# A change to a kernel

A Trainium2 kernel in raw Bass. Each change is traced through the code before it is run; then its result is given, and at the end why.

## The inputs

From the reference program:

~~~python
D_MODEL = 2048
BATCH = 1
SEQ = 256
DEPTH = 1
DEC_BATCH = 8
DEC_SEQ = 1
PAST_LEN = 2048
PAGE_SIZE = 128
HEAD_DIM = 128
H_DN = 8
H_MOBA = 8
W_DN = H_DN * HEAD_DIM
W_MOBA = H_MOBA * HEAD_DIM
W_MIX = W_DN + W_MOBA
CONV_W = 4
CONV_CH = 3 * W_DN
DN_CHUNK = 64
MOBA_BLOCK = 256
MOBA_TOPK = 3
MOBA_Q_CHUNK = 16
N_BUCKETS = 32
MAX_DISTANCE = 128
N_MEM = 256
H_X = 4
W_X = H_X * HEAD_DIM
D_FF = -(-(8 * D_MODEL) // (3 * 256)) * 256
ALPHA = (2 * DEPTH) ** 0.25
BETA_INIT = (8 * DEPTH) ** -0.25
LN_EPS = 1e-5
RMS_EPS = 1e-6
L2_EPS = 1e-6
OFF_ZA = 3 * W_DN
OFF_BA = 4 * W_DN
OFF_AA = OFF_BA + H_DN
OFF_QB = OFF_AA + H_DN
OFF_KB = OFF_QB + W_MOBA
OFF_VB = OFF_KB + W_MOBA
W_IN_COLS = OFF_VB + W_MOBA
kernel_name = 'hybrid_gdn_moba_decoder_step'
~~~

The reference program's inputs, by name, type and shape:

~~~text
x_prompt: float32 [1, 256, 2048]
x_sample: float32 [8, 1, 2048]
cache_k: float32 [1, 160, 128, 8, 128]
cache_v: float32 [1, 160, 128, 8, 128]
cache_mem_k: float32 [1, 8, 256, 4, 128]
cache_mem_v: float32 [1, 8, 256, 4, 128]
state_dn: float32 [1, 8, 8, 128, 128]
state_conv: float32 [1, 8, 3, 3072]
page_table: int32 [8, 16]
mem_prompt: float32 [1, 256, 2048]
w_in: float32 [1, 2048, 7184]
dn_conv_w: float32 [1, 4, 3072]
dn_a_log: float32 [1, 8]
dn_dt_bias: float32 [1, 8]
dn_norm_w: float32 [1, 128]
w_out: float32 [1, 2048, 2048]
rel_bias: float32 [32, 8]
x_wq: float32 [1, 2048, 512]
x_wkv: float32 [1, 2048, 1024]
x_wo: float32 [1, 512, 2048]
ffn_w1: float32 [1, 2048, 11264]
ffn_w2: float32 [1, 5632, 2048]
ln_g: float32 [1, 3, 2048]
ln_b: float32 [1, 3, 2048]
~~~

## The kernel

This version passes the check below. Parts that the changes do not touch are left out, as marked.

~~~python
from contextlib import ExitStack
import math
import numpy as np
import concourse.bass as bass
from concourse import mybir
F32 = mybir.dt.float32
F32R = mybir.dt.float32r
I32 = mybir.dt.int32
U32 = mybir.dt.uint32
ACT = mybir.ActivationFunctionType
ALU = mybir.AluOpType
AXX = mybir.AxisListType.X
ds = bass.ds
P = 128
D_MODEL = 2048
KC = D_MODEL // P
SEQ = 256
NSAMP = 8
T = SEQ + NSAMP
H = 8
HX = 4
# ... lines 22 to 30 left out
ALPHA = 2.0 ** 0.25
SCALE = P ** -0.5
LN_EPS, RMS_EPS, L2_EPS = 1e-5, 1e-6, 1e-6
NEG = -1e30
LEVELS = 7
CONV_ROWS = NSAMP * (CONV_W - 1) * 24
PARTS = 4
K_RING = 8
# ... lines 39 to 45 stand in the diff
    _at += _width
C_COLS = _at
def shape_constants():
    c = np.zeros((P, C_COLS), np.float32)
    def part(name):
        a, w = _C[name]
        return c[:, a:a + w]
    part("eye8")[:] = np.eye(8).reshape(1, 64)
# ... lines 54 to 60 stand in the diff
    for n in range(LEVELS):
        b = 1 << n
        s, t = r[:, None], r[None, :]
        part("levels")[:, n * P:(n + 1) * P] = (s // (2 * b) == t // (2 * b)) & ((t // b) % 2 == 1) & ((s // b) % 2 == 0)
    def bucket(d):
        d = np.maximum(d, 0)
        ratio = np.log(np.maximum(d, 16).astype(np.float32) / np.float32(16)) / np.float32(math.log(8))
        large = np.minimum(16 + (ratio.astype(np.float32) * np.float32(16)).astype(np.int32), 31)
        return np.where(d < 16, d, large)
    m = np.arange(OHW)
# ... lines 71 to 76 stand in the diff
        part("own_row")[b, b * H:(b + 1) * H] = 1.0
    part("iota")[:] = np.arange(8)[None]
    return c
class Steps:
    def __init__(self, sem, names, start=0):
        self.sem, self.start = sem, start
        self.n = len(names)
        self.order = {name: j + 1 for j, name in enumerate(names)}
        assert len(self.order) == self.n, names
    def at(self, name, i=0):
        return i * self.n + (self.start + self.order[name])
    def begin(self, i):
        return i * self.n + self.start
def wait(eng, steps, name, i=0):
    eng.wait_ge(steps.sem, steps.at(name, i))
def build(nc, a, o):
    ctx = ExitStack()
    with ctx:
        def sb(name, shape, dt=F32, stack=ctx):
            return stack.enter_context(nc.sbuf_tensor(name, shape, dt))
        def sem(name):
            return ctx.enter_context(nc.semaphore(name))
        def steps(name, names, start=0):
            return Steps(sem(name), names, start)
        gr_scratch = nc.dram_tensor("gr_scratch", (H, OHW), F32).ap()
# ... lines 102 to 104 left out
        def const(name, rows=P):
            at, w = _C[name]
            return C[0:rows, at:at + w]
        ident, ones = const("ident"), const("ones")
# ... lines 109 to 118 left out
        qb = sb("qb", [P, H, T], stack=mix)
        kv = sb("kv", [P, 2 * H, T], stack=mix)
# ... lines 121 to 141 left out
        kv_flat = kv[:].rearrange("p a n -> p (a n)")
        at = 0
        def small(width, rows_=P):
            nonlocal at
            at += width
            return kv_flat[0:rows_, at - width:at]
# ... lines 148 to 158 left out
        gr = small(OHW, 8)
# ... lines 160 to 162 left out
        assert at <= 8 * T
# ... lines 164 to 170 left out
        astat = sb("astat", [P, 3, 2], stack=mix)
# ... lines 172 to 176 left out
        def two(index):
            at = 9 * 4 * P + index * 2 * P
# ... lines 179 to 182 left out
        def span(room, at, width, rows_=P):
# ... lines 184 to 196 left out
        so = span(C, LEVELS_AT + 576, 64).rearrange("p (h b) -> p h b", h=H)
# ... lines 198 to 202 left out
        ATT = 5 * V_SLOT
        slope = span(kring_flat, ATT, 512).rearrange("p (s n) -> p s n", s=2)
        att_p = span(kring_flat, ATT + 512, 384)
# ... lines 206 to 223 left out
        def state_half(b, half):
            room_, at = s_rooms[b][half]
# ... lines 226 to 245 left out
        at = 0
        def room(width, rows_=P):
            nonlocal at
            at += width
            return spare[0:rows_, at - width:at]
# ... lines 251 to 257 left out
        assert at <= C_COLS - _C["levels"][0]
# ... lines 259 to 273 left out
        M = ctx.enter_context(nc.psum_tensor("M", [P, 6, 512], F32))
# ... lines 275 to 305 left out
                      [f"{n}{l}" for l in lv[1:-1] for n in ("t1_", "y_", "x_")] +
                      [f"t1_{LEVELS - 1}", f"y_{LEVELS - 1}", "y_end", "sdec", "sf", "ow"])
        b_mask = steps("b_mask", ["tg"] + [f"cm{l}" for l in lv])
        e_pe = steps("e_pe", ["own", "pt", "pown"])
        e_act = steps("e_act", ["exp", "pt"])
        e_dve = steps("e_dve", ["prod", "last"] + [f"c{n}" for n in range(BLOCKS)] +
                      ["own", "max", "rsum", "norm", "diag", "pown", "pv"])
        e_pool = steps("e_pool", ["zp", "zk"])
# ... lines 314 to 320 stand in the diff
        v_used, v_spread = sem("v_used"), sem("v_spread")
        d_state = [sem(f"d_state{s}") for s in range(2)]
        g_pe = steps("g_pe", ["kq", "rows0", "rows1", "turn"])
        g_act = steps("g_act", ["r0", "r1"])
        g_dve = steps("g_dve", ["kqp", "clear", "a", "k", "zk", "qk", "gq", "zq", "v0", "v1", "keep", "r0", "r1", "so"])
        w_pe = steps("w_pe", ["turn"])
        w_act = steps("w_act", ["rows"])
        w_dve = steps("w_dve", ["rows", "out"])
# ... lines 329 to 341 left out
        LN_PARTS = [slice(0, 2), slice(2, 4), slice(4, 8), slice(8, 12), slice(12, 14), slice(14, 16)]
# ... lines 343 to 353 left out
        x_dve = steps("x_dve", ["qz", "mx", "smx", "rc", "src", "spn", "pn", "xpz", "mv", "ol", "row2", "row3", "sol"])
# ... lines 355 to 370 left out
        A_, B_, C_, D_ = 2, 3, 4, 5
# ... lines 372 to 392 left out
        def upper(act, turn, u, nk=KC):
            act.wait_ge(raw_full[u % 2], turn * 32 + 16 * (u // 2 + 1))
            act.wait_ge(mm_done, turn * 4 + (u + 1))
            nc.scalar.copy(wh[:, u % 2, 0:nk], raw[:, u % 2, 0:nk]).then_inc(hi_done, 1)
# ... lines 397 to 405 left out
        def products(pe, out, s, w_at, x_hi, x_lo, nk, before=lambda k: None, after=lambda k: None, done=None, order=(),
                     read=None, read_at=()):
# ... lines 408 to 466 left out
        def load_values(eng, kind, group, heads):
            b, half = divmod(group, 2)
            at = (b * H + heads[0]) * 6
# ... lines 470 to 614 left out
        def _(pool):
            nc.gpsimd.memset(ab, 0.0).then_inc(s_pool.sem, 1)
            wait(pool, s_pool, "ab0")
            nc.gpsimd.memset(relb[32:33], NEG).then_inc(s_pool.sem, 1)
# ... lines 619 to 625 left out
            def keep_edge(i):
                pool.wait_ge(psum_free, 4 * (turn + i) + 5)
                nc.gpsimd.tensor_copy(edge[:, i:i + 17:8], pj[:, i:i + 17:8, SEQ - 3:T]).then_inc(a_pool.sem, 1)
# ... lines 629 to 635 left out
                nc.gpsimd.tensor_tensor(tg, over(const("tri")), g_hc[:, 2 * p:2 * p + 2].rearrange("p h c -> p (h c)")
                                        .unsqueeze(2).to_broadcast([P, 4, P]), ALU.mult).then_inc(b_mask.sem, 1)
# ... lines 638 to 656 left out
            pool.dma_start(o["kv"][:, 0:8], kv[:, 0:8]).then_inc(e_out, 16)
# ... lines 658 to 674 left out
            pool.dma_start(o["kv"][:, 8:16], kv[:, 8:16]).then_inc(e_out, 16)
# ... lines 676 to 690 left out
            def load_state(b):
                s = b % 2
                pool.dma_start(state[:, s], a["state_dn"][0, b].rearrange("h d e -> d h e")).then_inc(h_in[s], 16)
                pool.dma_start(ub[:, s].rearrange("p h n -> p (h n)"),
                               bass.AP(u_scratch.tensor, b * H * P, [[0, P], [1, H * P]])).then_inc(h_ub[s], 16)
# ... lines 696 to 708 left out
        def _(act):
# ... lines 710 to 716 left out
            for g in range(PARTS):
                part = slice(per * g, per * (g + 1))
                act.wait_ge(d_x[g], 16)
                nc.scalar.copy(xh[:, part], x_in[:, part]).then_inc(s_act.sem, 1)
                act.wait_ge(d_w[g] if g < PARTS - 1 else raw_full[0], 16)
                nc.scalar.copy(wh[:, 0, part], raw[:, 0, part]).then_inc(s_act.sem, 1)
                act.wait_ge(d_v[g] if g < PARTS - 1 else raw_full[1], 16)
                nc.scalar.copy(wh[:, 1, part], raw[:, 1, part]).then_inc(s_act.sem, 1)
            act.sem_inc(hi_done, 2)
            turn, n = STAGES["q"]
            def scaled(u):
                unit_done(act, turn, u)
                nc.scalar.mul(qb[:, u], psum_g[:, u % 2, 0:T], SCALE).then_inc(psum_free, 1)
# ... lines 730 to 735 left out
            nc.scalar.copy(wh[:, 0, 0:2 * per], raw[:, 0, 0:2 * per]).then_inc(s_act.sem, 1)
            act.wait_ge(d_y[2], 16)
            act.wait_ge(raw_full[0], 32)
            nc.scalar.copy(wh[:, 0, 2 * per:], raw[:, 0, 2 * per:]).then_inc(hi_done, 1)
# ... lines 740 to 742 left out
            nc.scalar.copy(abt, M[:, 0, 0:T]).then_inc(s_act.sem, 1)
# ... lines 744 to 749 left out
            nc.scalar.activation(y2, y3, ACT.Exp).then_inc(s_act.sem, 1)
            wait(act, s_act, "exp")
            nc.scalar.activation(y2, y2, ACT.Ln, bias=1.0).then_inc(s_act.sem, 1)
            act.wait_ge(d_small, 64)
            nc.scalar.activation(a_log, a_log, ACT.Exp).then_inc(s_act.sem, 1)
# ... lines 755 to 760 left out
            nc.scalar.activation(bdec[:], by_head(0), ACT.Exp).then_inc(s_act.sem, 1)
            nc.scalar.activation(dtot[:], by_head(16), ACT.Exp).then_inc(s_act.sem, 1)
            wait(act, s_dve, "tot")
            nc.scalar.activation(kdec[:], kdec[:], ACT.Exp).then_inc(s_act.sem, 1)
            nc.scalar.activation(sdec[:].rearrange("p b h -> p (b h)"), M[:, 2, 32:96], ACT.Exp).then_inc(s_act.sem, 1)
            nc.scalar.copy(sbeta[:].rearrange("p b h -> p (b h)"), M[:, 2, 96:160]).then_inc(s_act.sem, 1)
            nc.scalar.copy(beta[:], sigm[:, 0:2].rearrange("p c h -> p h c")).then_inc(s_act.sem, 1)
            nc.scalar.copy(g_hc[:], gates[:, 0:2].rearrange("p c h -> p h c")).then_inc(s_act.sem, 1)
            act.wait_ge(d_ptab, 16 * NSAMP)
            nc.scalar.copy(ptab[:], ptab_i[:]).then_inc(s_act.sem, 1)
            queries(5)
            wait(act, s_pe, "gr")
            nc.scalar.copy(gr, M[0:8, 3, 0:OHW]).then_inc(s_act.sem, 1)
            nc.scalar.copy(brow[:], M[0:64, 0, 0:130]).then_inc(s_act.sem, 1)
            wait(act, s_act, "gr")
            act.dma_start(gr_scratch, gr).then_inc(gr_done, 16)
# ... lines 777 to 779 left out
            def project(u):
# ... lines 781 to 787 left out
                if u >= FIRST_Z:
# ... lines 789 to 791 left out
                    nc.scalar.activation(zs[:, j], acc_[:, SEQ:T], ACT.Silu)
                    nc.scalar.activation(zt[:, j % 2], acc_[:, 0:SEQ], ACT.Silu).then_inc(z_act.sem, 1)
# ... lines 794 to 796 left out
                if u >= KEY_UNITS:
                    to = kv[:, H + u - KEY_UNITS]
                else:
                    to = pj[:, u // 4 + 8 * (u % 4)] if u % 4 < 3 else kv[:, u // 4]
                nc.scalar.copy(to, acc_[:, 0:T]).then_inc(psum_free, 1)
            def convolved(i):
# ... lines 803 to 806 left out
                nc.scalar.activation(cs[:, :, 0:SEQ], ct[:, 0:2, 0:SEQ], ACT.Silu).then_inc(a_act.sem, 1)
                nc.scalar.activation(smp[:, i:i + 17:8], ct[:, :, SEQ:T], ACT.Silu).then_inc(a_act.sem, 1)
                nc.scalar.activation(pj[:, i + 16, 0:SEQ], ct[:, 2, 0:SEQ], ACT.Silu).then_inc(a_act.sem, 1)
                wait(act, a_act, "silu_qk", i)
                nc.scalar.activation(rs, cs[:, :, 0:SEQ], ACT.Square).then_inc(a_act.sem, 1)
            def norms(i):
# ... lines 813 to 815 left out
                nc.scalar.activation(rs, M[:, D_].rearrange("p (s n) -> p s n", s=2), ACT.Ln, bias=L2_EPS).then_inc(a_act.sem, 1)
                wait(act, a_act, "log", i)
                nc.scalar.activation(rs, rs, ACT.Exp, scale=-0.5).then_inc(a_act.sem, 1)
            def decays(p):
# ... lines 820 to 822 left out
                nc.scalar.activation(egb, M[:, A_].rearrange("p (h c n) -> p h c n", h=2, c=2)[:, :, 1],
                                     ACT.Exp).then_inc(b_act.sem, 1)
                for w in range(4):
                    ins = nc.scalar.activation(dec[:, w], dec[:, w], ACT.Exp, bias=ngc[:, 2 * p + w // 2, w % 2:w % 2 + 1])
                ins.then_inc(b_act.sem, 1)
            uu_c = uu.rearrange("p (h c) n -> p c h n", c=2)
            def first_chunk(p):
                wait(act, b_pe, "u0", p)
                nc.scalar.mul(kcn, halves(A_), -1.0).then_inc(b_act.sem, 1)
                nc.scalar.copy(uu_c[:, 0], halves(A_, 1)).then_inc(b_act.sem, 1)
            def first_state(p):
                wait(act, b_pe, "s1", p)
                nc.scalar.copy(s1, halves(B_)).then_inc(b_act.sem, 1)
            def second_chunk(p):
                wait(act, b_pe, "u1", p)
                nc.scalar.copy(uu_c[:, 1], halves(C_)).then_inc(b_act.sem, 1)
            def outputs(p):
                wait(act, b_pe, "o", p)
                nc.scalar.activation(flat4(at0), M[:, A_], ACT.Square).then_inc(b_act.sem, 1)
                nc.scalar.copy(flat4(oc), M[:, A_]).then_inc(b_act.sem, 1)
            def output_norms(p):
                wait(act, b_pe, "rms", p)
                act.preload_act_table_set("natural_log_exp_and_others")
                nc.scalar.activation(flat4(t1), M[:, C_], ACT.Ln, bias=RMS_EPS, scale=1.0 / P).then_inc(b_act.sem, 1)
                wait(act, b_act, "log", p)
                nc.scalar.activation(flat4(t1), flat4(t1), ACT.Exp, scale=-0.5).then_inc(b_act.sem, 1)
            def value_rows(j):
                wait(act, c_pe, "tv", j)
# ... lines 851 to 864 stand in the diff
                j = u - FIRST_HEAD
                if u == KEY_UNITS:
                    act.wait_ge(k_used, K_RING + NSAMP * PAGES)
                    nc.scalar.copy(sraw[0:64, 0:1024].rearrange("p (g n) -> p g n", g=2), M[0:64, 0:2]).then_inc(se_act.sem, 1)
                    load_slope(0)
                    load_slope(1)
                elif u == KEY_UNITS + 1:
                    wait(act, a_act, "silu_s", n - 1)
                    nc.scalar.activation(smp_rs, smp[:, 0:16], ACT.Square).then_inc(n_act.sem, 1)
                elif u == KEY_UNITS + 2:
                    wait(act, n_pe, "sum")
                    nc.scalar.activation(smp_rs.rearrange("p c b -> p (c b)"), M[:, 1, 0:P], ACT.Ln, bias=L2_EPS).then_inc(n_act.sem, 1)
                    wait(act, n_act, "log")
                    nc.scalar.activation(smp_rs, smp_rs, ACT.Exp, scale=-0.5).then_inc(n_act.sem, 1)
                elif u == KEY_UNITS + 3:
                    wait(act, e_pe, "pown")
                    nc.scalar.copy(pt.rearrange("p t n -> p (t n)"), M[:, 0, 0:384]).then_inc(e_act.sem, 1)
# ... lines 882 to 891 left out
                if u in (UNITS - 4, UNITS - 3):
# ... lines 893 to 895 left out
                    for g in range(2):
                        ins = nc.scalar.copy(u_rows[32 * g:32 * g + 16, s], M[32 * g:32 * g + 16, 2 + s, 0:P])
                    ins.then_inc(g_act.sem, 1)
                if u == KEY_UNITS + 11:
                    act.wait_ge(v_used, 16)
                    wait(act, g_dve, "clear")
                    for g in range(2):
                        ins = nc.scalar.copy(v_rows[32 * g:32 * g + 8].rearrange("p s n -> p (s n)"),
                                             M[32 * g:32 * g + 8, 0, 0:256])
                    ins.then_inc(w_act.sem, 1)
                elif u == UNITS - 1:
                    wait(act, f_pe, "rms")
                    act.preload_act_table_set("natural_log_exp_and_others")
                    nc.scalar.activation(f_tmp[:, 1].rearrange("p h b -> p (h b)"), M[:, 4, 256:320], ACT.Ln, bias=RMS_EPS,
                                         scale=1.0 / P).then_inc(f_act.sem, 1)
                    wait(act, f_act, "log")
                    nc.scalar.activation(f_tmp[:, 1], f_tmp[:, 1], ACT.Exp, scale=-0.5).then_inc(f_act.sem, 1)
                    act.preload_act_table(ACT.Silu)
                    wait(act, w_dve, "out")
                    for g in range(2):
                        wait(act, f_pe, f"read{2 + g}")
                        nc.scalar.copy(xh[:, 8 + 4 * g:12 + 4 * g], qb[:, 4 * g:4 * g + 4]).then_inc(f_act.sem, 1)
# ... lines 918 to 932 left out
                if u == KEY_UNITS + 2:
                    wait(act, e_dve, "max")
                    nc.scalar.activation(probs, probs, ACT.Exp, bias=pstat[:, 0:1], accum_out=pstat[:, 1:2]).then_inc(e_act.sem, 1)
# ... lines 936 to 942 left out
            for g in range(2):
                nc.scalar.copy(xh[:, 4 * g:4 * g + 4], pj[:, 4 * g:4 * g + 4]).then_inc(f_act.sem, 1)
# ... lines 945 to 949 left out
            def layer_norm(i, before={}, after={}):
                r = ROUND[i]
                wait(act, l_dve, "vmax", r)
                nc.scalar.activation(rstd[:], rstd[:], ACT.Ln, bias=LN_EPS).then_inc(l_act.sem, 1)
                wait(act, l_act, "log", r)
                nc.scalar.activation(rstd[:], rstd[:], ACT.Exp, scale=-0.5).then_inc(l_act.sem, 1)
                for g, part in enumerate(LN_PARTS):
# ... lines 957 to 967 left out
                    nc.scalar.copy(xh[:, part], xf[:, part]).then_inc(l_act.sem, 1)
# ... lines 969 to 971 left out
            for i in range(n):
                for u in range(4):
# ... lines 974 to 976 left out
                    if i == 2:
                        part = slice(per * u, per * (u + 1))
                        act.wait_ge(d_mem, 16)
                        nc.scalar.copy(mem_h[:, part], mem_in[:, part]).then_inc(m_act.sem, 1)
                    square(0, turn, 4 * i + u, xf[:, 4 * i + u])
            def memory_keys(u):
                turn, _ = STAGES["wk"]
                unit_done(act, turn, u)
                nc.scalar.copy(mem_k[:, u], psum_g[:, u % 2, 0:N_MEM]).then_inc(psum_free, 1)
# ... lines 986 to 999 left out
            wait(act, x_dve, "mx")
            for h in range(HX):
                for t in range(2):
                    w = 2 * h + t
                    ins = nc.scalar.activation(xatt_p[:, w * 256:(w + 1) * 256], M[:, h, t * 256:(t + 1) * 256], ACT.Exp,
                                               bias=xp_stat[:, 0, w:w + 1], accum_out=xp_stat[:, 1, w:w + 1])
            ins.then_inc(x_act.sem, 1)
            wait(act, x_dve, "smx")
            nc.scalar.activation(xprob, M[:, 4, 0:N_MEM], ACT.Exp, bias=xs_stat[:, 0:1],
                                 accum_out=xs_stat[:, 1:2]).then_inc(x_act.sem, 1)
            upper_next(act, turn, 1)
            wait(act, x_pe, "pt")
            nc.scalar.copy(xatt_pt.rearrange("p (h n) -> p h n", h=HX), M[:, 0:4]).then_inc(x_act.sem, 1)
# ... lines 1013 to 1015 left out
            nc.scalar.copy(mem_v[:, 0], psum_g[:, 0]).then_inc(x_act.sem, 1)
# ... lines 1017 to 1019 left out
            nc.scalar.copy(xh[:, 0:4, 0:SEQ], M[:, 0:2].rearrange("p b (h n) -> p (b h) n", h=2)).then_inc(x_act.sem, 1)
            wait(act, x_pe, "v1")
            for g in range(2):
                nc.scalar.copy(xo_rows[:, g * P:(g + 1) * P], M[32 * g:32 * g + 8, 4, 0:P]).then_inc(x_act.sem, 1)
# ... lines 1024 to 1036 left out
            nc.scalar.copy(wide_h[:, :, T:T + 2], gb_columns[:, FIRST_WIDE:KC]).then_inc(r_act.sem, 1)
# ... lines 1038 to 1050 left out
            def weight_sums(turn, u, pair, peeled):
# ... lines 1052 to 1054 left out
                nc.scalar.copy(wgb[:, u], ffn_bank(u, peeled)[:, T:T + 2]).then_inc(wg_done, 1)
            def gate(slot, unit_, pair, first):
# ... lines 1057 to 1059 left out
                nc.scalar.activation(sg[:], tw[:, 0], ACT.Silu, bias=wgb[:, slot, 1:2]).then_inc(sg_done, 1)
            for u in range(RAW_UNITS):
                if u:
                    upper_next(act, turn + u // 4, u % 4)
                if u == 4:
                    wait(act, r_dve, "vmax")
                    nc.scalar.activation(rstd[:], rstd[:], ACT.Ln, bias=LN_EPS).then_inc(r_act.sem, 1)
                    wait(act, r_act, "log")
                    nc.scalar.activation(rstd[:], rstd[:], ACT.Exp, scale=-0.5).then_inc(r_act.sem, 1)
# ... lines 1069 to 1078 left out
            for s1_, s2_, first, nk in GROUPS:
# ... lines 1080 to 1090 left out
                if not last:
                    with act.Fori(0, n) as i:
                        for u in range(4):
                            upper_next(act, i + turn, u)
                            if s2_ == "w2a":
# ... lines 1096 to 1100 left out
                                nc.scalar.copy(xh[:, ds(i * 4 + u, 1)].rearrange("p a n -> p (a n)"), m).then_inc(up_done, 1)
# ... lines 1102 to 1116 left out
        def _(dve):
# ... lines 1118 to 1142 left out
            nc.vector.tensor_tensor(absel, ident[:, 0:16], ident[:, 32:48], ALU.add).then_inc(s_dve.sem, 1)
            wait(dve, s_dve, "sel1")
            nc.vector.tensor_tensor(absel, absel, ident[:, 64:80], ALU.add).then_inc(s_dve.sem, 1)
            wait(dve, s_dve, "sel2")
            nc.vector.tensor_tensor(absel, absel, ident[:, 112:128], ALU.add).then_inc(s_dve.sem, 1)
# ... lines 1148 to 1156 left out
            nc.vector.tensor_tensor(y1, ab[:, :, 8:16], by_chunk(dt_bias), ALU.add).then_inc(s_dve.sem, 1)
# ... lines 1158 to 1161 left out
            nc.vector.scalar_tensor_tensor(y3, y1, 0.0, y2, ALU.max, ALU.add).then_inc(s_dve.sem, 1)
# ... lines 1163 to 1173 left out
            nc.vector.tensor_tensor(kdec[:], M[:, 2, 16:32].rearrange("p (h c) -> p h c", c=2), ngc[:],
                                    ALU.add).then_inc(s_dve.sem, 1)
# ... lines 1176 to 1181 left out
            for j in range(3):
# ... lines 1183 to 1186 left out
                if j:
                    wait(dve, s_dve, f"cv{j}")
                    nc.vector.tensor_tensor(sconv[:], sconv[:], ctmp, ALU.add).then_inc(s_dve.sem, 1)
# ... lines 1190 to 1192 left out
            for b in range(NSAMP):
                at = b * H * 32 + (b % 4) * H
# ... lines 1195 to 1198 left out
            def convolve(i, s):
# ... lines 1200 to 1204 left out
                for k in (1, 2, 3):
                    wait(dve, a_dve, f"t{k - 1}{s}", i)
                    nc.vector.scalar_tensor_tensor(ct[:, s, k:SEQ], head(s, i)[:, 0:SEQ - k], w(3 - k),
                                                   ct[:, s, k:SEQ], ALU.mult, ALU.add).then_inc(a_dve.sem, 1)
            def convolve_samples(i):
                nc.vector.tensor_tensor(ct[:, :, SEQ:T], ct[:, :, SEQ:T], sconv[:, i:i + 17:8], ALU.add).then_inc(a_dve.sem, 1)
            def normalise(i):
# ... lines 1212 to 1214 left out
                nc.vector.tensor_tensor(head(1, i)[:, 0:SEQ], cs[:, 1, 0:SEQ], rs[:, 1], ALU.mult).then_inc(a_nrm.sem, 1)
# ... lines 1216 to 1233 left out
                    vec(nc.vector.tensor_tensor(dec, bank4(A_), over(const("future")), ALU.add))
# ... lines 1235 to 1288 left out
            def pick_blocks():
                wait(dve, se_act, "rows0")
                wait(dve, se_dve, "rows1")
                nc.vector.tensor_reduce(gate, sraw[0:64].rearrange("p (n t) -> p n t", n=BLOCKS), AXX, ALU.add).then_inc(se_dve.sem, 1)
# ... lines 1293 to 1299 left out
                nc.vector.tensor_tensor(picked[:], best_f[:, 0:TOPK].unsqueeze(2).to_broadcast([64, TOPK, BLOCKS]),
                                        const("iota", 64).unsqueeze(1).to_broadcast([64, TOPK, BLOCKS]),
                                        ALU.is_equal).then_inc(se_dve.sem, 1)
            def pick_pages():
# ... lines 1304 to 1311 left out
                nc.vector.tensor_reduce(page_f[:, 0:6], pick_page.rearrange("p j s n -> p (j s) n"), AXX,
                                        ALU.add).then_inc(se_dve.sem, 1)
# ... lines 1314 to 1321 left out
            def own_products():
                dve.wait_ge(psum_free, 4 * turn + KEY_UNITS + 2)
                nc.vector.tensor_tensor(prod.rearrange("p b h -> p h b"), qb[:, :, SEQ:T], kv[:, 0:8, SEQ:T],
                                        ALU.mult).then_inc(e_dve.sem, 1)
            def last_page():
                nc.vector.scalar_tensor_tensor(sraw[0:64, 15 * P:], sraw[0:64, 15 * P:], brow[:, 128:129], brow[:, 0:P],
                                               ALU.subtract, ALU.add).then_inc(e_dve.sem, 1)
                wait(dve, e_dve, "last")
            def gather_blocks(first, last):
                for n_ in range(first, last):
# ... lines 1332 to 1334 left out
                    for j in range(TOPK):
# ... lines 1336 to 1338 left out
                        else:
                            ins = nc.vector.scalar_tensor_tensor(dst, block_n, picked[:, j, n_:n_ + 1], dst, ALU.mult, ALU.add)
                    ins.then_inc(e_dve.sem, 1)
            def largest():
                wait(dve, e_pe, "own")
                nc.vector.scalar_tensor_tensor(probs[:, 768:769], M[0:64, 0, 448:449], brow[:, 128:129], brow[:, 129:130],
                                               ALU.subtract, ALU.add).then_inc(e_dve.sem, 1)
                wait(dve, e_dve, "own")
                nc.vector.tensor_reduce(pstat[:, 0:1], probs, AXX, ALU.max, negate=True).then_inc(e_dve.sem, 1)
            def probabilities():
# ... lines 1349 to 1352 left out
                wait(dve, e_dve, "norm")
                nc.vector.tensor_scalar(own_diag, ident[0:64, 0:64], probs[:, 768:769], None, ALU.mult).then_inc(e_dve.sem, 1)
            def spread(b):
                if b:
                    dve.wait_ge(v_used, 2 * b)
                else:
                    wait(dve, e_pool, "zp")
                    wait(dve, e_act, "pt")
# ... lines 1361 to 1368 stand in the diff
                wait(dve, c_dve, "rc", j)
                nc.vector.tensor_scalar(att_p[:, 0:P], att_p[:, 0:P], astat[:, 2, 0:1], None, ALU.mult)
                nc.vector.tensor_scalar(att_p[:, P:3 * P], att_p[:, P:3 * P], astat[:, 2, 1:2], None, ALU.mult).then_inc(c_dve.sem, 1)
            def head_out(j):
                wait(dve, c_pe, "oo", j)
                nc.vector.tensor_copy(qb[:, j, 0:SEQ], M[:, D_, 256:512]).then_inc(c_dve.sem, 1)
            def gated(j):
                wait(dve, z_act, "z", j)
                wait(dve, b_dve, "ow", j // 2)
                nc.vector.tensor_tensor(pj[:, j, 0:SEQ], pj[:, j, 0:SEQ], zt[:, j % 2], ALU.mult).then_inc(z_dve.sem, 1)
            s_q, s_k, s_v = (smp[:, 8 * s:8 * s + 8].rearrange("p h b -> p b h") for s in range(3))
            def sample_products():
                wait(dve, n_dve, "k")
                nc.vector.tensor_tensor(dsm[:, 0], s_q, s_k, ALU.mult).then_inc(g_dve.sem, 1)
            def sample_delta():
                kq = M[:, 4, 0:64].rearrange("p (b h) -> p b h", b=NSAMP)
                zk_flat = zk.rearrange("p b h c -> p b (h c)")
# ... lines 1386 to 1395 left out
                nc.vector.tensor_tensor(zk_flat[:, :, 8:128:17], dsm[:, 0], dsm[:, 2], ALU.add).then_inc(g_dve.sem, 1)
# ... lines 1397 to 1417 left out
            def value_out():
                wait(dve, w_pe, "turn")
                wait(dve, e_dve, "pv")
                nc.vector.tensor_tensor(qb[:, :, SEQ:T].rearrange("p (s g) b -> p s g b", s=2),
                                        M[:, 1, 0:256].rearrange("p (s g r) -> p s g r", s=2, g=4)[:, :, :, 0:8],
                                        pv.rearrange("p (s g) b -> p s g b", s=2), ALU.add).then_inc(w_dve.sem, 1)
            for u in range(UNITS):
                p, r = pair_at(u)
                j = u - FIRST_HEAD
                step = lambda c: delta(p, 4 * r + c) if p >= 0 else None
                if 0 <= j - 1 < H:
                    scores_norm(j - 1)
                step(0)
                if u == KEY_UNITS + 3:
                    probabilities()
                step(1)
# ... lines 1434 to 1443 left out
                step(2)
# ... lines 1445 to 1465 left out
                elif u == KEY_UNITS + 9:
                    dve.wait_ge(psum_free, 4 * turn + FIRST_Z + 2)
                    wait(dve, e_dve, "pown")
                    nc.vector.tensor_tensor(pv, kv[:, 8:16, SEQ:T], pown.rearrange("p b h -> p h b"), ALU.mult).then_inc(e_dve.sem, 1)
# ... lines 1470 to 1491 left out
            for g in (2, 3, 0, 1):
                if g == 3:
                    gated(H - 1)
                    wait(dve, f_dve, "ow")
                    nc.vector.tensor_tensor(pj[:, 0:8, SEQ:T], so, zs, ALU.mult).then_inc(f_dve.sem, 1)
# ... lines 1497 to 1500 left out
            def add_to_acc(i, u, m):
                dve.wait_ge(psum_free, 4 * STAGES["out" if i == 0 else "w2c"][0] + u + 3)
                dve.wait_ge(sum_done, SUMS[i] + u + 1)
                nc.vector.tensor_tensor(acc[:], acc[:], m, ALU.add).then_inc(sum_done, 1)
            def add_square(i, u):
                dve.wait_ge(sq_made, SQUARES[i] + u + 1)
                dve.wait_ge(sq_added, SUMS[i] + u + 1)
                nc.vector.tensor_tensor(acc2[:], acc2[:], xt[:, u % 2], ALU.add).then_inc(sq_added, 1)
# ... lines 1509 to 1514 left out
            def layer_norm(i, between={}):
                at = lambda name: between[name]() if name in between else None
# ... lines 1517 to 1571 left out
            for u in range(4 * n):
# ... lines 1573 to 1579 left out
                nc.vector.scalar_tensor_tensor(m, m, ALPHA, psum_g[:, u % 2, 0:T], ALU.mult, ALU.add).then_inc(psum_free, 1)
# ... lines 1581 to 1604 left out
            nc.vector.tensor_reduce(xp_stat[:, 0], M[:, 0:4].rearrange("p h (t n) -> p (h t) n", t=2), AXX, ALU.max,
                                    negate=True).then_inc(x_dve.sem, 1)
            wait(dve, x_pe, "ss")
            nc.vector.tensor_reduce(xs_stat[:, 0:1], M[:, 4, 0:N_MEM], AXX, ALU.max, negate=True).then_inc(x_dve.sem, 1)
# ... lines 1609 to 1614 left out
            wait(dve, x_dve, "rc")
# ... lines 1616 to 1636 left out
            nc.vector.tensor_tensor(xl[:, 0:4, 0:SEQ], M[:, 0:2].rearrange("p b (h n) -> p (b h) n", h=2),
                                    xh[:, 0:4, 0:SEQ].bitcast(F32), ALU.subtract).then_inc(x_dve.sem, 1)
# ... lines 1639 to 1670 left out
            nc.vector.scalar_tensor_tensor(xf[:, 12:14], xf[:, 12:14], ALPHA, M[:, 4:6, 0:T], ALU.mult, ALU.add).then_inc(r_dve.sem, 1)
# ... lines 1672 to 1674 left out
            nc.vector.scalar_tensor_tensor(xf[:, 14:16], xf[:, 14:16], ALPHA, psum_g[:, :, 0:T], ALU.mult,
                                           ALU.add).then_inc(psum_free, 1)
# ... lines 1677 to 1679 left out
            def first_sum(src, dst):
                nc.vector.tensor_tensor(dst, src[:, 0:4], src[:, 4:8], ALU.add).then_inc(r_dve.sem, 1)
            def other_sums(names, src, dst):
                for g in (2, 3):
                    wait(dve, r_dve, names[g - 2])
                    nc.vector.tensor_tensor(dst, dst, src[:, 4 * g:4 * g + 4], ALU.add).then_inc(r_dve.sem, 1)
                wait(dve, r_dve, names[2])
                nc.vector.tensor_tensor(dst[:, 0:2], dst[:, 0:2], dst[:, 2:4], ALU.add).then_inc(r_dve.sem, 1)
                wait(dve, r_dve, names[3])
                nc.vector.tensor_tensor(dst[:, 0], dst[:, 0], dst[:, 1], ALU.add).then_inc(r_dve.sem, 1)
            def evict(turn, u, unit_, pair, peeled):
# ... lines 1691 to 1694 left out
                nc.vector.scalar_tensor_tensor(tw[:, h], mean[:], wgb[:, u, 0:1], ffn_bank(u, peeled)[:, 0:T], ALU.mult,
                                               ALU.add).then_inc(psum_free, 1)
                dve.wait_ge(psum_free, turn * 4 + (u + 3))
                nc.vector.tensor_tensor(tw[:, h], tw[:, h], rstd[:], ALU.mult).then_inc(fx_done, 1)
            def gated_pair(u, unit_, pair, j):
# ... lines 1700 to 1703 left out
                nc.vector.scalar_tensor_tensor(gu[:, half], tw[:, 1], wgb[:, u, 1:2], sg[:], ALU.add, ALU.mult).then_inc(gu_done, 1)
# ... lines 1705 to 1751 left out
            def gate_unit(turn, u, at, first, half, j):
                unit_done(dve, turn, u)
                dve.wait_ge(psum_free, at + (u + 2))
                dve.wait_ge(gl_done, j + (first + 1))
                nc.vector.tensor_tensor(gu[:, half], sg[:], psum_g[:, 1, 0:T], ALU.mult).then_inc(psum_free, 1)
                dve.wait_ge(psum_free, at + (u + 3))
# ... lines 1758 to 1765 left out
            for s1_, s2_, first, nk in GROUPS:
                turn, n = STAGES[s1_]
                if s1_ == "w1b":
                    with dve.Fori(0, n // 2) as i:
                        for s in range(2):
                            for u in range(4):
# ... lines 1772 to 1780 left out
                                elif u == 2:
                                    dve.wait_ge(h_dve.sem, i * 6 + (3 * s + 2))
                                    nc.vector.tensor_tensor(state[:, s], state[:, s], ub[:, s], ALU.add).then_inc(h_dve.sem, 1)
# ... lines 1784 to 1793 left out
                def onto_residual(i, u, m, nk_next, squared=-1, chunk=None):
# ... lines 1795 to 1804 left out
                    nc.vector.scalar_tensor_tensor(m, m, ALPHA if s2_ == "w2a" else 1.0, psum_g[:, u % 2, 0:T], ALU.mult,
                                                   ALU.add).then_inc(psum_free, 1)
                if not last:
                    with dve.Fori(0, n) as i:
                        for u in range(4):
                            m = xf[:, ds(i * 4 + u, 1)].rearrange("p a n -> p (a n)")
                            if s2_ == "w2a":
                                nc.vector.tensor_tensor(m, m, mean[:], ALU.add).then_inc(ctr_done, 1)
# ... lines 1813 to 1822 left out
        def _(pe):
# ... lines 1824 to 1857 left out
            nc.tensor.matmul(M[0:8, 1, 32:48], abt[:, SEQ:T], absel, start=True, stop=True).then_inc(s_pe.sem, 1)
# ... lines 1859 to 1862 left out
            nc.tensor.matmul(M[:, 2, 0:16], const("tri"), g_hc, start=True, stop=True)
            nc.tensor.matmul(M[:, 2, 16:32], ones, g_hc, start=True, stop=True)
            nc.tensor.matmul(M[:, 2, 32:96], const("ones", 8), gsp.rearrange("p b h -> p (b h)"), start=True, stop=True)
            nc.tensor.matmul(M[:, 2, 96:160], const("ones", 8), bsp.rearrange("p b h -> p (b h)"), start=True,
                             stop=True).then_inc(s_pe.sem, 1)
            unit(pe, turn + 1, 1, XH, XL)
            wait(pe, s_pool, "relr")
            nc.tensor.matmul(M[0:8, 3, 0:OHW], relb, const("onehot_p", 33), start=True, stop=True)
# ... lines 1871 to 1891 left out
            def norms(i):
                wait(pe, a_act, "square", i)
                nc.tensor.matmul(M[:, D_], ones, rs.rearrange("p s n -> p (s n)"), start=True, stop=True).then_inc(a_pe.sem, 1)
            def delta(p, s):
# ... lines 1896 to 1903 left out
                if s == 0:
                    wait(pe, b_mask, "tg", p)
                    nc.tensor.matmul(M[:, A_], ones, flat4(tg), start=True, stop=True).then_inc(b_pe.sem, 1)
# ... lines 1907 to 1909 left out
                elif s == 2:
                    for w in range(4):
                        last = nc.tensor.transpose(col(C_, w), own(1, w), ident)
# ... lines 1913 to 1917 left out
                elif s == 4:
                    wait(pe, b_dve, "at0", p)
                    for w in range(4):
                        last = nc.tensor.transpose(col(B_, w), own(2, w), ident)
                    last.then_inc(b_pe.sem, 1)
                elif 5 <= s < 5 + 2 * LEVELS:
                    l, xy = divmod(s - 5, 2)
                    if not xy and l == 0:
                        wait(pe, b_mask, "cm0", p)
                        wait(pe, b_dve, "vb", p)
                        for w in range(4):
                            last = nc.tensor.transpose(col(A_, w), cm[:, w], ident)
                        last.then_inc(b_pe.sem, 1)
                    elif not xy:
# ... lines 1932 to 1934 left out
                        for w in range(4):
                            last = nc.tensor.transpose(col(C_, w), xi[:, w], ident)
# ... lines 1937 to 1965 left out
                elif s == 27:
                    wait(pe, b_act, "sq", p)
                    nc.tensor.matmul(M[:, C_], ones, flat4(at0), start=True, stop=True).then_inc(b_pe.sem, 1)
            def value_turn(j):
                pe.wait_ge(psum_free, 4 * turn + KEY_UNITS + j + 3)
                if j == 0:
                    wait(pe, a_act, "log", 7)
                else:
                    wait(pe, c_dve, "oo", j - 1)
                for t in range(2):
# ... lines 1976 to 1988 stand in the diff
                for w in range(3):
                    last = nc.tensor.transpose(M[:, 1, w * P:(w + 1) * P], att_p[:, w * P:(w + 1) * P], ident)
                last.then_inc(c_pe.sem, 1)
            def head_values(j):
                wait(pe, c_act, "tp", j)
                nc.tensor.matmul(M[:, D_, 256:256 + P], vk_rows[:, 0], att_pt[:, 0], start=True, stop=True)
                nc.tensor.matmul(M[:, D_, 256 + P:512], vk_rows[:, 0], att_pt[:, 1], start=True, stop=False)
                nc.tensor.matmul(M[:, D_, 256 + P:512], vk_rows[:, 1], att_pt[:, 2], start=False, stop=True).then_inc(c_pe.sem, 1)
# ... lines 1997 to 2010 left out
            def state_rows(s):
# ... lines 2012 to 2019 left out
                for g in range(4):
                    last = nc.tensor.matmul(M[32 * g:32 * g + 16, 2 + s, 0:P], vz[:, 4 * s + g], ident, start=False, stop=True,
                                            skip_group_check=True)
                last.then_inc(g_pe.sem, 1)
            def beside(u, k):
# ... lines 2025 to 2032 left out
                if k == 1:
                    if u == KEY_UNITS + 1:
# ... lines 2035 to 2037 left out
                        nc.tensor.matmul(M[0:64, 0, 448:449], prod.rearrange("p b h -> p (b h)"), ones[:, 0:1], start=True,
                                         stop=True).then_inc(e_pe.sem, 1)
                    elif u == KEY_UNITS + 2:
                        wait(pe, n_act, "sq")
                        nc.tensor.matmul(M[:, 1, 0:P], ones, smp_rs.rearrange("p c b -> p (c b)"), start=True,
                                         stop=True).then_inc(n_pe.sem, 1)
                elif k == 5:
                    if u == UNITS - 4:
                        wait(pe, w_act, "rows")
                        wait(pe, w_dve, "rows")
                        for s in range(2):
                            last = nc.tensor.transpose(M[:, 1, s * P:(s + 1) * P], v_rows[:, s], ident)
# ... lines 2050 to 2053 left out
                elif k == 9:
                    if u == KEY_UNITS + 3:
                        wait(pe, e_dve, "norm")
                        for t in range(6):
                            last = nc.tensor.transpose(M[:, 0, t * 64:(t + 1) * 64], probs[:, t * P:(t + 1) * P], ident[0:64, 0:64])
                        last.then_inc(e_pe.sem, 1)
                        wait(pe, e_dve, "diag")
                        nc.tensor.matmul(M[:, 0, 384:448], const("ones", 64), own_diag, start=True, stop=True).then_inc(e_pe.sem, 1)
# ... lines 2062 to 2147 left out
            for bh in range(2):
                for h in range(HX):
                    for g in range(4):
                        b = 4 * bh + g
                        at = (b * HX + h) * 32
# ... lines 2153 to 2225 left out
            for u in range(RAW_UNITS):
# ... lines 2227 to 2233 left out
                if u == 2:
                    wait(pe, r_dve, "sum")
                    nc.tensor.matmul(M[:, 0, 0:T], ones, fsum[:, 0], start=True, stop=True).then_inc(x_pe.sem, 1)
                elif u == 3:
                    wait(pe, r_dve, "sq")
                    nc.tensor.matmul(M[:, 1, 0:T], ones, xt[:, 0], start=True, stop=True).then_inc(x_pe.sem, 1)
# ... lines 2240 to 2296 left out
def returned(o, inputs):
    y = o["y"].transpose(2, 1, 0).reshape(T, D_MODEL)
    kv = o["kv"].reshape(P, 2, H, T).transpose(1, 3, 2, 0)
# ... lines 2300 to 2316 left out
~~~

## The check

Each version is built for the chip and then run in the instruction-level simulator with its race detector on. The run must end, and the outputs must be finite and agree with the reference within bounds. A version can fail by a data race, a semaphore race, a deadlock, NaN or inf, wrong values, a read of memory that it has not written, or a refusal by the build. The simulator fills memory that was never written with NaN and refuses most reads of bytes that still belong to an earlier tile.

## Change 1, to the kernel above

~~~diff
--- before.py
+++ after.py
@@ -39,7 +39,7 @@
 OHW = 384
 _C = {}
 _at = 0
-for _name, _width in (("ident", P), ("flip", P), ("tri", P), ("future", P), ("ones", P), ("eye8", 64), ("eye4", 16),
+for _name, _width in (("ident", P), ("tri", P), ("future", P), ("ones", P), ("eye8", 64), ("eye4", 16),
                       ("levels", LEVELS * P), ("onehot_p", OHW), ("onehot_s", 130), ("own_row", 64),
                       ("iota", 8)):
     _C[_name] = (_at, _width)
@@ -54,7 +54,6 @@
     part("eye4")[:] = np.eye(4).reshape(1, 16)
     r = np.arange(P)
     part("ident")[:] = np.eye(P)
-    part("flip")[:] = np.eye(P)[::-1]
     part("tri")[:] = r[:, None] <= r[None, :]
     part("future")[:] = np.where(r[:, None] <= r[None, :], 0.0, NEG)
     part("ones")[:] = 1.0
@@ -71,6 +70,7 @@
     past = m <= 255
     part("onehot_p")[bucket(255 - m[past]), m[past]] = 1.0
     part("onehot_p")[32, m[~past]] = 1.0
+    part("onehot_p")[:] = part("onehot_p")[:, ::-1].copy()
     s = np.concatenate([128 - np.arange(128), [129, 0]])
     part("onehot_s")[bucket(s), np.arange(130)] = 1.0
     for b in range(NSAMP):
@@ -314,7 +314,7 @@
         e_out = sem("e_out")
         c_pe = steps("c_pe", ["tv", "sc", "tp", "oo"])
         c_act = steps("c_act", ["tv", "e", "tp"])
-        c_dve = steps("c_dve", ["mx", "rc", "pr", "oo"])
+        c_dve = steps("c_dve", ["big", "mx", "rc", "pr", "oo"])
         z_act, z_dve = (steps(f"z_{e}", [name]) for e, name in (("act", "z"), ("dve", "oz")))
         slope_in = [sem(f"slope_in{s}") for s in range(2)]
         v_full = [sem(f"v_full{s}") for s in range(12)]
@@ -851,14 +851,14 @@
                 nc.scalar.copy(vk_rows.rearrange("p w n -> p (w n)"), M[:, D_, 0:256]).then_inc(c_act.sem, 1)
             def exps(j):
                 wait(act, c_dve, "mx", j)
-                nc.scalar.activation(att_p[:, 0:P], M[:, 1, 0:P], ACT.Exp, bias=astat[:, 0, 0:1], accum_out=astat[:, 1, 0:1])
-                nc.scalar.activation(att_p[:, P:3 * P], M[:, 1, P:3 * P], ACT.Exp, bias=astat[:, 0, 1:2],
+                nc.scalar.activation(att_p[:, 0:P], att_p[:, 0:P], ACT.Exp, bias=astat[:, 0, 0:1], accum_out=astat[:, 1, 0:1])
+                nc.scalar.activation(att_p[:, P:3 * P], att_p[:, P:3 * P], ACT.Exp, bias=astat[:, 0, 1:2],
                                      accum_out=astat[:, 1, 1:2]).then_inc(c_act.sem, 1)
             def turned(j):
                 wait(act, c_pe, "tp", j)
                 nc.scalar.copy(att_pt.rearrange("p w n -> p (w n)"), M[:, 1, 0:384]).then_inc(c_act.sem, 1)
             def load_slope(j):
-                act.dma_start(slope[:, j % 2], bass.AP(gr_scratch.tensor, j * OHW, [[1, P], [1, SEQ]])).then_inc(slope_in[j % 2], 16)
+                act.dma_start(slope[:, j % 2], bass.AP(gr_scratch.tensor, j * OHW + 1, [[1, P], [1, SEQ]])).then_inc(slope_in[j % 2], 16)
             for u in range(UNITS):
                 upper(act, turn, u + 1)
                 p, r = pair_at(u)
@@ -1361,8 +1361,14 @@
                 nc.vector.tensor_copy(zp[:, :, :, 7], pt[:, :, b * H:(b + 1) * H]).then_inc(v_spread, 1)
             def scores_max(j):
                 wait(dve, c_pe, "sc", j)
-                nc.vector.tensor_reduce(astat[:, 0, 0:1], M[:, 1, 0:P], AXX, ALU.max, negate=True)
-                nc.vector.tensor_reduce(astat[:, 0, 1:2], M[:, 1, P:3 * P], AXX, ALU.max, negate=True).then_inc(c_dve.sem, 1)
+                dve.wait_ge(slope_in[j % 2], 16 * (j // 2 + 1))
+                for t in range(2):
+                    part = slice(P * t, P * t + P * (t + 1))
+                    last = nc.vector.tensor_tensor_reduce(att_p[:, part], M[:, 1, part], slope[:, j % 2, 0:P * (t + 1)][:, ::-1], 1.0, NEG,
+                                                          ALU.add, ALU.max, astat[:, 0, t:t + 1])
+                last.then_inc(c_dve.sem, 1)
+                wait(dve, c_dve, "big", j)
+                nc.vector.tensor_scalar(astat[:, 0], astat[:, 0], -1.0, None, ALU.mult).then_inc(c_dve.sem, 1)
             def scores_norm(j):
                 wait(dve, c_act, "e", j)
                 nc.vector.reciprocal(astat[:, 2], astat[:, 1]).then_inc(c_dve.sem, 1)
@@ -1976,13 +1982,11 @@
                     last = nc.tensor.transpose(M[:, D_, t * P:(t + 1) * P], kv[:, H + j, t * P:(t + 1) * P], ident)
                 last.then_inc(c_pe.sem, 1)
             def head_scores(j):
-                pe.wait_ge(slope_in[j % 2], 16 * (j // 2 + 1))
                 if j == 0:
                     wait(pe, n_act, "log")
                 for t in range(2):
                     out = M[:, 1, P * t:P * t + P * (t + 1)]
-                    nc.tensor.matmul(out, qb[:, j, t * P:(t + 1) * P], kv[:, j, 0:P * (t + 1)], start=True, stop=False)
-                    last = nc.tensor.matmul(out, const("flip"), slope[:, j % 2, P * (1 - t):SEQ], start=False, stop=True)
+                    last = nc.tensor.matmul(out, qb[:, j, t * P:(t + 1) * P], kv[:, j, 0:P * (t + 1)], start=True, stop=True)
                 last.then_inc(c_pe.sem, 1)
             def head_turn(j):
                 wait(pe, c_dve, "pr", j)
~~~

### Trace

1. Hunks in order.
 - Table: `("flip", P)` leaves `_C`; every later offset in C drops by 128 columns.
 - `shape_constants`: the flip fill goes; onehot_p is reversed along its 384 columns.
 - `c_dve` gains "big", so five steps per head.
 - `exps`: ACT reads att_p in place instead of M bank 1.
 - `load_slope`: DRAM offset `j * OHW + 1`.
 - `scores_max`: waits on slope_in, two `tensor_tensor_reduce` writing att_p and astat[:, 0], then a negating `tensor_scalar`.
 - `head_scores`: PE loses the slope_in wait and the flip matmul; each q·k matmul has start=True, stop=True.

2. Old bias. slope[k, n] = gr[j, k+n]. The flip matmul gives row p the value slope[127-p, P*(1-t)+n] = gr[127-p+128(1-t)+n]. Column m carries distance 255-m, so d = p+128t-n.

3. New bias. gr'[m] = gr[383-m] and slope'[p, i] = gr'[1+p+i]. The read is reversed over W = 128(t+1): i = W-1-n gives gr'[p+W-n] = gr[383-p-W+n], with distance p+W-128-n = p+128t-n. Checks:
 - t=0, p=0, n=0: gr'[128] = gr[255], d=0, right.
 - t=0, p=0, n=1: gr'[127] = gr[256], the NEG row, right.
 - t=1, p=127, n=0: gr'[383] = gr[0], d=255, right.
 The +1 and the reversal agree.

4. Does the shifted load leave gr_scratch? For j=7 the last index is 7*384+1+127+255 = 3071, the last of 8*384 = 3072 elements. No overrun. All 256 columns of a slope slot are filled, so both widths, 128 and 256, read written bytes.

5. Does dropping flip disturb C? The assert `at <= C_COLS - _C["levels"][0]` compares two quantities that both fall by 128, and `so` is placed relative to LEVELS_AT. The `ident[:, 112:128]` slices stay inside ident. The only printed `const("flip")` is the removed one; whether an omitted line names it is not visible. `const("onehot_p", 33)` still finds row 32, reversed with the rest. brow comes from onehot_s columns, which are untouched.

6. Operands of `tensor_tensor_reduce`. in0 is M[:, 1, part], PSUM fp32; in1 is slope, SBUF fp32 with step -1; out is att_p, SBUF. part is 0:128 for t=0 and 128:384 for t=1, so shapes are 128 and 256 on both sides. The Trainium skill allows VectorE at most one PSUM tensor input, which holds here. Only one SBUF tensor input exists, so the two-quadrant hazard does not arise. The arguments read as scale 1.0, seed NEG, add, max, accumulator astat[:, 0, t:t+1]. The skill does not say how the builder spells this call or takes `[::-1]`; that remains uncertainty, not a finding.

7. Values. Each row has at least its diagonal unmasked, so the max is finite and above the NEG seed. The old reduce used negate=True; now astat[:, 0] is multiplied by -1.0, giving -max for both halves. `exps` then computes exp(att_p - max), with masked entries exp(about -1e30) = 0. The sums are positive, so the reciprocal is finite.

8. Same-engine read-after-write on astat. The skill warns that a small statistic read by the next VectorE op may be stale without a semaphore. Here `last.then_inc(c_dve.sem, 1)` is followed by `wait(dve, c_dve, "big", j)`, value 5j+1. The t=0 instruction has no increment of its own, but it precedes the incrementing one on the strict-FIFO VectorE queue. "mx" is then 5j+2. For j=0: big 1, mx 2, rc 3, pr 4, oo 5; for j=3: 16 to 20; for j=7: 36 to 40. Printed increments per head: two in scores_max, reciprocal one, the two norm multiplies one, head_out one: five, matching the names.

9. ACT in place. `wait(act, c_dve, "mx", j)` covers both att_p writes, since mx is issued only after big was met. ACT reads and writes att_p elementwise at the same addresses. Its second instruction works on other columns, 128:384.

10. Is the earlier att_p write safe against old ring contents at j=0? att_p lies in kring_flat beside slope. The first writer used to be ACT, which had itself passed `act.wait_ge(k_used, K_RING + NSAMP * PAGES)`. DVE has no printed wait on k_used, but it now waits slope_in[0] >= 16, and that DMA is issued by ACT only after the k_used wait. The order reaches DVE through the slope semaphore.

11. att_p between heads. For j=4, PE transposes att_p of head 3 at c_pe value 4*3+3 = 15; DVE waits "sc" of head 4, 4*4+2 = 18, and PE completes matmuls in order. ACT's exp of head 3 is covered by `wait(dve, c_act, "e", j)` in scores_norm(3), earlier on DVE since its "rc" precedes the next head's "big". The same wait covers ACT's read of astat[:, 0] before it is overwritten.

12. What did the removed PE wait protect? Bank 1 at j=0: ACT copies M[0:64, 0:2] at KEY_UNITS and reads M[:, 1, 0:P] for the Ln at KEY_UNITS+2. `wait(pe, n_act, "log")` remains and lies after both on ACT's FIFO. For j>=1, ACT's `turned(j-1)` reads bank 1; `head_values(j-1)` on PE waits c_act "tp" before the next scores. DVE's bank read ends before "mx", and head_turn(j) waits "pr" before writing the bank. No engine pair overlaps in bank 1.

13. Two start=True matmuls share bank 1. The second clears written-bits for the bank, but the first is already complete with nothing left to accumulate, and data stays. Harmless.

14. Slope slot reuse. DVE is now the reader, so load_slope(j+2) must follow the reductions of head j. The lines placing later loads on ACT are left out. If a load follows exps(j), `wait(act, c_dve, "mx", j)` closes both the overwrite and the slope_in threshold; if it precedes exps behind only "sc", a race would exist. Nothing printed shows the latter. Thresholds for j=0, 2, 6 on slot 0 are 16, 32, 64, one load each, as PE had them.

15. Cycle? Slopes 0 and 1 are issued at KEY_UNITS without needing any head's result. PE's scores no longer depend on slope, so one edge was removed and its replacement on DVE sits after "sc", which the old PE wait already preceded. No new cycle appears.

16. Weighing. Algebra, bounds, counts and bank order all close. The riskiest new access is DVE's write of att_p with its slope read; `dve.wait_ge(slope_in[j % 2], 16 * (j // 2 + 1))` closes it for the first head, and ACT's "mx" wait most plausibly closes the slot reuse. Remaining doubt lies in the omitted placement of load_slope and the builder's form of the fused call. The forecast is that the version should pass.

Verdict before the run: it passes the check (chance of passing: 82 in 100).

### Result

The version passed the check.

## Why change 1 passed

A near version was refused by the build:

~~~text
AssertionError: matmul: the stationary operand (lhsT) lowers to [[2112, 128], [-1, 128]], whose free dimension has a negative step; the compiler back end reads the stationary operand back to front, so lhsT cannot be reversed (the compiler back end: "RHS AP cannot have negative stride")
  line 422, in products: after(k)
  line 2105, in <lambda>: unit(pe, turn, u, XH, XL, after=lambda k: beside(u, k))
  line 2084, in beside: head_scores(j)
  line 1992, in head_scores: last = nc.tensor.matmul(out, backwards(qb[:, j, t * P:(t + 1) * P]), kv[:, j, 0:P * (t + 1)], start=True, stop=True)
~~~

From that version to this one:

~~~diff
--- before.py
+++ after.py
@@ -71,4 +71,5 @@
     part("onehot_p")[bucket(255 - m[past]), m[past]] = 1.0
     part("onehot_p")[32, m[~past]] = 1.0
+    part("onehot_p")[:] = part("onehot_p")[:, ::-1].copy()
     s = np.concatenate([128 - np.arange(128), [129, 0]])
     part("onehot_s")[bucket(s), np.arange(130)] = 1.0
@@ -87,8 +88,4 @@
     def begin(self, i):
         return i * self.n + self.start
-def backwards(x):
-    at = list(x.ap)
-    step, count = at[-1]
-    return bass.AP(x.tensor, x.offset + step * (count - 1), at[:-1] + [[-step, count]])
 def wait(eng, steps, name, i=0):
     eng.wait_ge(steps.sem, steps.at(name, i))
@@ -862,5 +859,5 @@
                 nc.scalar.copy(att_pt.rearrange("p w n -> p (w n)"), M[:, 1, 0:384]).then_inc(c_act.sem, 1)
             def load_slope(j):
-                act.dma_start(slope[:, j % 2], bass.AP(gr_scratch.tensor, j * OHW, [[1, P], [1, SEQ]])).then_inc(slope_in[j % 2], 16)
+                act.dma_start(slope[:, j % 2], bass.AP(gr_scratch.tensor, j * OHW + 1, [[1, P], [1, SEQ]])).then_inc(slope_in[j % 2], 16)
             for u in range(UNITS):
                 upper(act, turn, u + 1)
@@ -1368,5 +1365,5 @@
                 for t in range(2):
                     part = slice(P * t, P * t + P * (t + 1))
-                    last = nc.vector.tensor_tensor_reduce(att_p[:, part], M[:, 1, part], slope[:, j % 2, P * (1 - t):SEQ], 1.0, NEG,
+                    last = nc.vector.tensor_tensor_reduce(att_p[:, part], M[:, 1, part], slope[:, j % 2, 0:P * (t + 1)][:, ::-1], 1.0, NEG,
                                                           ALU.add, ALU.max, astat[:, 0, t:t + 1])
                 last.then_inc(c_dve.sem, 1)
@@ -1381,5 +1378,5 @@
             def head_out(j):
                 wait(dve, c_pe, "oo", j)
-                nc.vector.tensor_copy(qb[:, j, 0:SEQ].rearrange("p (t n) -> p t n", t=2), backwards(M[:, D_, 256:512].rearrange("p (t n) -> p t n", t=2))).then_inc(c_dve.sem, 1)
+                nc.vector.tensor_copy(qb[:, j, 0:SEQ], M[:, D_, 256:512]).then_inc(c_dve.sem, 1)
             def gated(j):
                 wait(dve, z_act, "z", j)
@@ -1990,5 +1987,5 @@
                 for t in range(2):
                     out = M[:, 1, P * t:P * t + P * (t + 1)]
-                    last = nc.tensor.matmul(out, backwards(qb[:, j, t * P:(t + 1) * P]), kv[:, j, 0:P * (t + 1)], start=True, stop=True)
+                    last = nc.tensor.matmul(out, qb[:, j, t * P:(t + 1) * P], kv[:, j, 0:P * (t + 1)], start=True, stop=True)
                 last.then_inc(c_pe.sem, 1)
             def head_turn(j):
~~~

The change drops the matmul that added the bias through `const("flip")`, so the row reversal must come from somewhere else. Three lines share it. `part("onehot_p")[:, ::-1].copy()` reverses the table. `j * OHW + 1` shifts the load. `slope[:, j % 2, 0:P * (t + 1)][:, ::-1]` reads it backwards. Row p, key n then gets, in the numbering of the old, unreversed table, `gr[383 - p - P*(t+1) + n]`, distance p + 128t - n, as before.

The near version left the table unreversed and reversed the queries instead, with `backwards(qb[:, j, t * P:(t + 1) * P])` as the stationary operand, then undid that in `head_out`. The build refused it: lhsT lowered to `[[2112, 128], [-1, 128]]`, a negative free step. That rule comes from the message. Here lhsT is the plain `qb` slice, and the negative step sits on a VectorE input, which the build accepted.

The order is kept by `dve.wait_ge(slope_in[j % 2], 16 * (j // 2 + 1))`, which replaces PE's wait, by `wait(dve, c_dve, "big", j)` before the negation reads `astat[:, 0]`, and by ACT's "mx" wait before it rewrites `att_p`. The skill page on VectorE says a small statistic read by the next DVE op with no semaphore can be stale.

On a chip. No chip run of this version is shown, and a pass in the simulator leaves that open.

The trace in hindsight. The forecast was right. Steps 3, 8 and 10 decided it: index algebra, the "big" wait, and first use of `att_p`. Step 5 is false in "compares two quantities that both fall by 128": the assert compares `at` with `C_COLS - _C["levels"][0]`; both terms of that difference fall by 128, so the limit changes by 0. The recounted indices (3071, 383) and counts (36 to 40 for j=7) hold. The pass settles the doubts of steps 5 and 6 on an omitted `const("flip")` and on the builder's form of the fused call with `[::-1]`. Step 14 rested on left-out lines; the simulator's race detector found no race over slot reuse. Step 12 leaned partly on the left-out issue order on PE.

To carry over. When a permutation matmul is replaced by a reversed read, recompute the index for both block widths, including any offset of one, and check which operand carries the negative step: the build refuses it on a matmul's lhsT, while it accepted it on this VectorE SBUF input.
